# A change to a kernel

A Trainium2 kernel in raw Bass for eight cores. Each change is traced through the code before it is run; then its result is given, and at the end why.

## The inputs

From the reference program:

~~~python
D_MODEL = 1024
BATCH = 1
SEQ = 2048
DEPTH = 1
D_CONV = D_MODEL
CONV_WIDTH = 3
HEAD_DIM = 64
N_HEADS = D_MODEL // HEAD_DIM
N_KV_HEADS = 2
GROUP = N_HEADS // N_KV_HEADS
D_ATTN = N_HEADS * HEAD_DIM
D_KV = N_KV_HEADS * HEAD_DIM
WINDOW = 128
BLOCK = WINDOW
ROPE_THETA = 10000.0
RMS_EPS = 1e-6
SPLITS = (D_CONV, D_CONV, D_CONV, D_CONV, D_ATTN, D_KV, D_KV, D_ATTN, D_MODEL, D_MODEL)
D_IN = int(sum(SPLITS))
SPLIT_IDX = [int(s) for s in np.cumsum(SPLITS)[:-1]]
kernel_name = "hybrid_shortconv_swa_sink_gated_merge"
_drawn_inputs = setup_inputs
def setup_inputs(seed: int = 0) -> dict:
    key = jax.random.key(seed)
    ks = jax.random.split(key, 10)
    f32 = jnp.float32
    x = jax.random.normal(ks[0], (BATCH, SEQ, D_MODEL), f32)
    g_pre = 1.0 + 0.05 * jax.random.normal(ks[1], (DEPTH, D_MODEL), f32)
    g_post = 1.0 + 0.05 * jax.random.normal(ks[2], (DEPTH, D_MODEL), f32)
    w_in = jax.random.normal(ks[3], (DEPTH, D_MODEL, D_IN), f32) * D_MODEL ** -0.5
    w_conv = jax.random.normal(ks[4], (DEPTH, CONV_WIDTH, D_CONV), f32) * CONV_WIDTH ** -0.5
    sinks = 0.5 * jax.random.normal(ks[5], (DEPTH, N_HEADS), f32)
    w_proj_conv = jax.random.normal(ks[6], (DEPTH, D_CONV, D_MODEL), f32) * D_CONV ** -0.5
    w_proj_attn = jax.random.normal(ks[7], (DEPTH, D_ATTN, D_MODEL), f32) * D_ATTN ** -0.5
    w_out = jax.random.normal(ks[8], (DEPTH, D_MODEL, D_MODEL), f32) * D_MODEL ** -0.5
    return {"x": x, "g_pre": g_pre, "g_post": g_post, "w_in": w_in, "w_conv": w_conv,
            "sinks": sinks, "w_proj_conv": w_proj_conv, "w_proj_attn": w_proj_attn, "w_out": w_out}
def setup_inputs(seed=0):
    import zlib
    import numpy as np
    out = dict(_drawn_inputs(seed))
    spreads = {}
    factors = {'sinks': 8.0}
    for name, (base, spread) in spreads.items():
        noise = np.random.default_rng([zlib.crc32(name.encode()), seed]).standard_normal(out[name].shape)
        drawn = base * np.exp(spread * noise) if base else spread * noise
        out[name] = __import__('jax').numpy.asarray(drawn.astype(out[name].dtype))
    for name, factor in factors.items():
        out[name] = (out[name] * factor).astype(out[name].dtype)
    return out
~~~

## The kernel

This version passes the check below. Parts that the changes do not touch are left out, as marked.

~~~python
from contextlib import ExitStack
import numpy as np
import concourse.bass as bass
from concourse import mybir
F32 = mybir.dt.float32
F32R = mybir.dt.float32r
ACT = mybir.ActivationFunctionType
ALU = mybir.AluOpType
P = 128
CORES = 8
SEQ, D = 2048, 1024
KT = D // P
T = SEQ // CORES
TT = T // P
HALO = P
TILES = TT + 1
HEADS, HD, KVH = 16, 64, 2
UNIT_HEADS = 4
BLOCKS = TT
STEPS = HEADS // UNIT_HEADS * BLOCKS
EPS = 1e-6
MASKED = -1e30
TAPS = 3
HALF = 512
COLS = 1024
KV, Q, CONV, ZA, GATES, YAB, Y, UNITS = 0, 2, 10, 42, 50, 66, 82, 90
SLABS = KT // 2
Y_ORDER = [(0, 0), (0, 1), (1, 0), (1, 1), (0, 2), (0, 3), (1, 2), (1, 3)]
RAW_PAIRS = 3
BUFS = 5
AHEAD = 4
RING = 4
USE_KV, USE_Q = 0, TILES
USE_CONV = USE_Q + 2 * TT
USE_ZA = USE_CONV + 4 * KT
USE_GATES = USE_ZA + KT // 2
USE_YAB = USE_GATES + 4 * TT
USE_MERGED = USE_YAB + 4 * TT
def scores_after(step):
    return CONV + 2 + 4 * step
def build(nc, x, weights, g_pre, g_post, w_conv, sinks, tables, masks, out):
    ctx = ExitStack()
    with ctx:
        def sbuf(name, shape, dtype=F32):
            return ctx.enter_context(nc.sbuf_tensor(name, shape, dtype))
        def sem(name):
            return ctx.enter_context(nc.semaphore(name))
        def f32(ap):
            return ap.bitcast(F32)
# ... lines 50 to 56 left out
        kk = sbuf("kk", [P, KVH, 2, HALO + T], F32R)
        vv = sbuf("vv", [P, TILES, KVH, 2 * HD], F32R)
        ua_hi = sbuf("ua_hi", [P, KT, T], F32R)
        ua_lo = sbuf("ua_lo", [P, KT, T], F32R)
        conv = sbuf("conv", [P, KT, T])
        zc = sbuf("zc", [P, KT, T])
        att = sbuf("att", [P, KT, T])
        gates = sbuf("gates", [P, 2, TT, D])
        prob = sbuf("prob", [P, 2, UNIT_HEADS, 2 * P])
        pt_hi = sbuf("pt_hi", [P, 2, UNIT_HEADS, P], F32R)
        pt_lo = sbuf("pt_lo", [P, 2, UNIT_HEADS, P], F32R)
        otmp = sbuf("otmp", [P, 2, P])
        conv_c = sbuf("conv_c", [P, 2, T + 2])
        conv_u = sbuf("conv_u", [P, T + 2])
        conv_y = sbuf("conv_y", [P, T])
        rope = sbuf("rope", [P, TILES, 2, HD])
        mask = sbuf("mask", [P, BLOCKS + 1, 2 * P])
        ident = sbuf("ident", [P, P])
        taps = sbuf("taps", [P, KT, TAPS])
        sink = sbuf("sink", [P, HEADS])
        rowmax = sbuf("rowmax", [P, 2, UNIT_HEADS])
        negmax = sbuf("negmax", [P, 2, UNIT_HEADS])
        sinkd = sbuf("sinkd", [P, 2, UNIT_HEADS])
        rowsum = sbuf("rowsum", [P, 2, UNIT_HEADS])
        denom = sbuf("denom", [P, 2, UNIT_HEADS])
        rden = sbuf("rden", [P, 2, UNIT_HEADS])
        x_mean = sbuf("x_mean", [P, TILES])
        x_rstd = sbuf("x_rstd", [P, TILES])
        y_mean = sbuf("y_mean", [P, 2, TT])
        y_left = sbuf("y_left", [P, TT])
        y_rstd = sbuf("y_rstd", [P, TT])
        eps = sbuf("eps", [P, 1])
        power = sbuf("power", [P, 1])
        gpre_cols = sbuf("gpre_cols", [P, KT])
        carrier = sbuf("carrier", [P, 1])
        flat_gates = gates[:, :, :, :].rearrange("p m t d -> p (m t) d")
        x_normed_rows = flat_gates[:, 0:TILES, :]
        za_sig = gates[:, 1, 1, :].rearrange("p (a n) -> p a n", a=2)
        gpre_wide = prob[:, 0, :, :].rearrange("p h k -> p (h k)").rearrange("p (c n) -> p c n", n=P)
        gpost = prob[:, 1, :, :].rearrange("p h k -> p (h k)")
        halo_rows = zc[:, 0:SLABS, :].rearrange("p a n -> p (a n)")
        y_rows = zc[:, :, :].rearrange("p (t a) n -> p t (a n)", t=TT)
        att_rows = att[:, :, :].rearrange("p (r a) n -> p r (a n)", a=2)
        conv_rows = conv[:, :, :].rearrange("p (r a) n -> p r (a n)", a=2)
        rotated_q = [att_rows[:, 0, :], att_rows[:, 1, :], conv_rows[:, 2, :], conv_rows[:, 3, :]]
        rotated_k, rotate_tmp = att_rows[:, 3, :], att_rows[:, 2, :]
        ub_hi, ub_lo = qu[:, 0:KT, :], qu[:, KT:2 * KT, :]
        m_hi, m_lo = h_hi[:, :, 0:T], h_lo[:, :, 0:T]
        pt_hi_flat, pt_lo_flat = (a[:, :, :, :].rearrange("p s h n -> p (s h n)") for a in (pt_hi, pt_lo))
        zeros = qu[:, 0:2, :]
        def input_rows(t):
            return halo_rows if t == 0 else x_rows[:, t - 1, :]
        ring_ps = ctx.enter_context(nc.psum_tensor("ring_ps", [P, RING, HALF], F32))
        side_ps = ctx.enter_context(nc.psum_tensor("side_ps", [P, 4, HALF], F32))
        s_ps = side_ps[:, 0:2, :].rearrange("p k n -> p (k n)").rearrange("p (h k) -> p h k", h=UNIT_HEADS)
        pt_flat, q_flat, o_flat = side_ps[:, 0:2, :].rearrange("p k n -> p (k n)"), side_ps[:, 2, :], side_ps[:, 3, :]
        pt_ps = pt_flat.rearrange("p (s h n) -> p s h n", s=2, h=UNIT_HEADS)
        q_ps = q_flat.rearrange("p (c n) -> p c n", n=P)
        o_ps = o_flat.rearrange("p (h n) -> p h n", h=UNIT_HEADS)
        k_ps = o_flat[:, 0:TILES * P].rearrange("p (t n) -> p t n", n=P)
        m_ps = [[q_ps, o_ps], [ring_ps[:, (USE_MERGED + t) % RING, :].rearrange("p (c n) -> p c n", n=P)
                               for t in range(TT)]]
        def rows_ps(t):
            first = 2 * (t % 2)
            return side_ps[:, first:first + 2, :].rearrange("p k n -> p (k n)").rearrange("p (c n) -> p c n", n=P)
        gpre = ring_ps[:, RING - 2:RING, :].rearrange("p k n -> p (k n)")
        def bank(use):
            return ring_ps[:, use % RING, :]
        def y_bank(half, t):
            return side_ps[:, TT * half + t, :]
        x_loaded = [sem(f"x_loaded{t}") for t in range(TILES)]
        gpre_loaded = sem("gpre_loaded")
        ident_loaded = sem("ident_loaded")
        consts_loaded = sem("consts_loaded")
        gpost_loaded = sem("gpost_loaded")
        kv_loaded = [sem(f"kv_loaded{i}") for i in range(KV, Q)]
        w_loaded = [sem(f"w_loaded{i}") for i in range(RAW_PAIRS)]
        w_hi_ready = sem("w_hi_ready")
        w_lo_ready = sem("w_lo_ready")
        unit_done = sem("unit_done")
        bank_free = [sem(f"bank_free{i}") for i in range(RING)]
        zeros_set = sem("zeros_set")
        root_consts_set = sem("root_consts_set")
        gpre_widened = sem("gpre_widened")
        gpre_ready = sem("gpre_ready")
        x_mean_ready = sem("x_mean_ready")
        x_rstd_ready = sem("x_rstd_ready")
        x_normed = sem("x_normed")
        h_transposed = sem("h_transposed")
        h_hi_ready = sem("h_hi_ready")
        h_ready = sem("h_ready")
        kv_ready = sem("kv_ready")
        v_hi_ready = sem("v_hi_ready")
        rope_parts = sem("rope_parts")
        roped = sem("roped")
        k_transposed = sem("k_transposed")
        k_hi_ready = sem("k_hi_ready")
        k_ready = sem("k_ready")
        q_transposed = sem("q_transposed")
        q_hi_ready = sem("q_hi_ready")
        q_ready = sem("q_ready")
        scores_ready = sem("scores_ready")
        scores_used = sem("scores_used")
        negmax_ready = sem("negmax_ready")
        exp_done = sem("exp_done")
        denom_ready = sem("denom_ready")
        rden_ready = sem("rden_ready")
        probs_ready = sem("probs_ready")
        pt_transposed = sem("pt_transposed")
        pt_hi_ready = sem("pt_hi_ready")
        pt_lo_ready = sem("pt_lo_ready")
        o_ready = sem("o_ready")
        o_moved = sem("o_moved")
        o_added = sem("o_added")
        conv_c_ready = sem("conv_c_ready")
        tap_done = sem("tap_done")
        conv_gated = sem("conv_gated")
        z_sig = sem("z_sig")
        ua_mixed = sem("ua_mixed")
        ua_hi_ready = sem("ua_hi_ready")
        ua_ready = sem("ua_ready")
        za_sig_ready = sem("za_sig_ready")
        ub_gated = sem("ub_gated")
        ub_hi_ready = sem("ub_hi_ready")
        ub_ready = sem("ub_ready")
        merged = sem("merged")
        m_transposed = sem("m_transposed")
        m_hi_ready = sem("m_hi_ready")
        m_ready = sem("m_ready")
        y_ready = sem("y_ready")
        y_mean_ready = sem("y_mean_ready")
        squares_summed = sem("squares_summed")
        y_left_ready = sem("y_left_ready")
        y_rstd_ready = sem("y_rstd_ready")
        y_gained = sem("y_gained")
        y_summed = sem("y_summed")
        out_stored = sem("out_stored")
        N_CONSTS = 4 * 16
        def token_cols(t):
            return slice(t * P, (t + 1) * P)
        def own_cols(t):
            return slice(HALO + t * P, HALO + (t + 1) * P)
        block = ctx.enter_context(nc.Block())
        @block.sync
        def _(sp):
            def load_pair(pair):
                sp.dma_start(w_raw[:, pair % RAW_PAIRS, :, :], weights[pair].rearrange("p (a n) -> p a n", a=2))\
                    .then_inc(w_loaded[pair % RAW_PAIRS], 16)
            def load_x(t):
                sp.dma_start(input_rows(t), x[t * P:(t + 1) * P, :]).then_inc(x_loaded[t], 16)
            load_x(0)
            sp.dma_start(gpre_cols[:, :], g_pre).then_inc(gpre_loaded, 16)
            sp.dma_start(ident[:, :], masks[:, 0:P]).then_inc(ident_loaded, 16)
            for unit in range(KV, Q):
                sp.dma_start(w_raw[:, 0, unit, :], weights[0, :, unit * COLS:(unit + 1) * COLS])\
                    .then_inc(kv_loaded[unit], 16)
                load_x(unit + 1)
            load_pair(1)
            sp.dma_start(rope[:, :, :, :], tables.rearrange("p (t a d) -> p t a d", t=TILES, a=2))\
                .then_inc(consts_loaded, 16)
            sp.dma_start(mask[:, :, :], masks[:, P:].rearrange("p (b k) -> p b k", b=BLOCKS + 1))\
                .then_inc(consts_loaded, 16)
            sp.dma_start(taps[:, :, :], w_conv).then_inc(consts_loaded, 16)
            sp.dma_start(sink[:, :], sinks.broadcast_to([P, HEADS])).then_inc(consts_loaded, 16)
            load_pair(2)
            for pair in range(RAW_PAIRS, UNITS // 2):
                sp.wait_ge(w_lo_ready, 2 * (pair - RAW_PAIRS) + 2)
                load_pair(pair)
            sp.wait_ge(pt_transposed, STEPS)
            sp.dma_start(gpost, g_post.broadcast_to([P, D])).then_inc(gpost_loaded, 16)
            for t in range(TT):
                for half in range(2):
                    cols = slice(half * HALF, (half + 1) * HALF)
                    sp.wait_ge(y_summed, 2 * t + half + 1)
                    sp.dma_start(out[t * P:(t + 1) * P, cols], y_rows[:, t, cols]).then_inc(out_stored, 16)
            sp.wait_ge(out_stored, TT * 2 * 16)
        @block.tensor
        def _(pe):
            def wait_weights(unit):
                pe.wait_ge(w_lo_ready, unit + 1)
            def parts(unit, k_tiles):
                return [w[:, unit % BUFS, :].rearrange("p (a n) -> p a n", a=k_tiles) for w in (w_hi, w_lo)]
            def wait_bank(use):
                if use >= RING:
                    pe.wait_ge(bank_free[use % RING], use // RING)
            def feature_unit(unit, dst, cols):
                wait_weights(unit)
                hi, lo = parts(unit, KT)
                for kt in range(KT):
                    for n, (w, moving) in enumerate(((lo, h_hi), (hi, h_lo), (hi, h_hi))):
                        ins = nc.tensor.matmul(dst, w[:, kt, :], moving[:, kt, cols],
                                               start=kt == 0 and n == 0, stop=kt == KT - 1 and n == 2)
                ins.then_inc(unit_done, 1)
            def slab(unit, s, t, dst, a_hi, a_lo, cols):
                hi, lo = parts(unit, 2)
                for a in range(2):
                    kt = 2 * s + a
                    for n, (left, w) in enumerate(((a_lo, hi), (a_hi, lo), (a_hi, hi))):
                        ins = nc.tensor.matmul(dst, left[:, kt, cols], w[:, a, :],
                                               start=kt == 0 and n == 0, stop=kt == KT - 1 and n == 2)
                return ins
            def slab_unit(unit, s, use, a_hi, a_lo, cols_of):
                wait_weights(unit)
                for t in range(TT):
                    if s == 0:
                        wait_bank(use + t)
                    ins = slab(unit, s, t, bank(use + t), a_hi, a_lo, cols_of(t))
                ins.then_inc(unit_done, 1)
            def warm_up(count):
                for _ in range(count):
                    nc.tensor.matmul(bank(USE_KV), zeros[:, 0, 0:P], zeros.rearrange("p a n -> p (a n)"),
                                     start=True, stop=True)
            def spread_gain():
                pe.wait_ge(ident_loaded, 16)
                pe.wait_ge(gpre_widened, 1)
                for c in range(KT):
                    ins = nc.tensor.transpose(gpre[:, c * P:(c + 1) * P], gpre_wide[:, c, :], ident[:, :])
                ins.then_inc(gpre_ready, 1)
            def transpose_h(t, half):
                pe.wait_ge(x_normed, 2 * t + half + 1)
                if t >= 2:
                    pe.wait_ge(h_ready, 2 * (t - 2) + half + 1)
                for c in range(half * SLABS, (half + 1) * SLABS):
                    ins = nc.tensor.transpose(rows_ps(t)[:, c, :], x_normed_rows[:, t, c * P:(c + 1) * P], ident[:, :])
                ins.then_inc(h_transposed, 1)
            def kv_tile(t, unit):
                dst = bank(USE_KV + t)[:, 0:2 * KVH * HD]
                hi, lo = parts(unit, SLABS)
                if t == 0:
                    pe.wait_ge(w_hi_ready, unit + 1)
                for left, left_ready in ((h_hi, h_hi_ready), (h_lo, h_ready)):
                    pe.wait_ge(left_ready, 2 * t + unit + 1)
                    for a in range(SLABS):
                        kt = SLABS * unit + a
                        nc.tensor.matmul(dst, left[:, kt, token_cols(t)], hi[:, a, :],
                                         start=left is h_hi and kt == 0, stop=False)
                if t == 0:
                    wait_weights(unit)
                for a in range(SLABS):
                    kt = SLABS * unit + a
                    ins = nc.tensor.matmul(dst, h_hi[:, kt, token_cols(t)], lo[:, a, :],
                                           start=False, stop=kt == KT - 1)
                if unit == Q - 1:
                    ins.then_inc(kv_ready, 1)
                elif t == TILES - 1:
                    ins.then_inc(unit_done, 1)
            def transpose_k():
                pe.wait_ge(roped, TILES)
                for t in range(TILES):
                    ins = nc.tensor.transpose(k_ps[:, t, :], rotated_k[:, token_cols(t)], ident[:, :])
                ins.then_inc(k_transposed, 1)
            def transpose_q(n):
                pe.wait_ge(roped, TILES + n + 1)
                if n > 0:
                    pe.wait_ge(q_ready, n)
                for c in range(HALF // P):
                    ins = nc.tensor.transpose(q_ps[:, c, :], rotated_q[n][:, c * P:(c + 1) * P], ident[:, :])
                ins.then_inc(q_transposed, 1)
# ... lines 315 to 328 left out
            def transpose_p(u):
                pe.wait_ge(probs_ready, u + 1)
                pe.wait_ge(scores_used, min(u + 2, STEPS))
                if u > 0:
                    pe.wait_ge(pt_lo_ready, u)
                for side in range(2):
                    for head in range(UNIT_HEADS):
                        ins = nc.tensor.transpose(pt_ps[:, side, head, :], prob[:, u % 2, head, side * P:(side + 1) * P],
                                                  ident[:, :])
                ins.then_inc(pt_transposed, 1)
            def values(u):
                g, b = divmod(u, BLOCKS)
                pe.wait_ge(pt_lo_ready, u + 1)
                if u == 0:
                    for t in range(TILES):
                        pe.wait_ge(bank_free[(USE_KV + t) % RING], 1)
                if u > 0:
                    pe.wait_ge(o_added, u)
                for n in range(4):
                    side, pt = n // 2, (pt_lo, pt_hi)[n % 2]
                    ins = nc.tensor.matmul(o_flat, vv[:, b + side, g // 2, :],
                                           pt[:, side, :, :].rearrange("p h n -> p (h n)"), start=n == 0, stop=n == 3)
                ins.then_inc(o_ready, 1)
            def attention(unit):
                for u in range(STEPS):
                    behind = unit - scores_after(u)
                    if behind == 6:
                        transpose_p(u)
                    if behind == 9:
                        values(u)
                    if behind == 0:
                        scores(u)
            def transpose_merged(half, t):
                pe.wait_ge(merged, TT * half + t + 1)
                if half == 0 and t == 0:
                    pe.wait_ge(q_ready, 2 * TT)
                if half == 0 and t == 1:
                    pe.wait_ge(o_added, STEPS)
                if half == 1:
                    wait_bank(USE_MERGED + t)
                for c in range(HALF // P):
                    ins = nc.tensor.transpose(m_ps[half][t][:, c, :],
                                              gates[:, 0, t, half * HALF + c * P:half * HALF + (c + 1) * P], ident[:, :])
                ins.then_inc(m_transposed, 1)
            pe.wait_ge(zeros_set, 1)
            warm_up(7)
            spread_gain()
            warm_up(3)
            for half in range(2):
                transpose_h(0, half)
            for t in range(TILES):
                kv_tile(t, 0)
                if t + 1 < TILES:
                    for half in range(2):
                        transpose_h(t + 1, half)
# ... lines 384 to 391 left out
            for unit in range(CONV, ZA):
# ... lines 393 to 395 left out
                before = 2 if which < 2 else 0
                feature_unit(unit, bank(use)[:, 0:T + before], slice(HALO - before, HALO + T))
                if unit in (CONV + 2, CONV + 3):
                    transpose_q(TT + unit - CONV - 2)
                attention(unit)
            for unit in range(ZA, GATES):
                pair, k = divmod(unit - ZA, 2)
                if k == 0:
                    wait_bank(USE_ZA + pair)
                feature_unit(unit, bank(USE_ZA + pair)[:, k * T:(k + 1) * T], slice(HALO, HALO + T))
                attention(unit)
            for unit in range(GATES, YAB):
# ... lines 408 to 419 left out
            def output_slab(unit, t):
                half, s = Y_ORDER[unit - Y]
                return slab(unit, s, t, y_bank(half, t), m_hi, m_lo, token_cols(t))
            for unit in range(Y, UNITS - 2):
# ... lines 424 to 426 left out
                for t in range(TT):
                    ins = output_slab(unit, t)
                    if s == SLABS - 1:
                        ins.then_inc(y_ready, 1)
                if s < SLABS - 1:
                    ins.then_inc(unit_done, 1)
                if unit in (Y + 1, Y + 2):
                    transpose_merged(1, unit - Y - 1)
            for t in range(TT):
                for unit in (UNITS - 2, UNITS - 1):
                    wait_weights(unit)
                    ins = output_slab(unit, t)
                ins.then_inc(y_ready, 1)
        @block.scalar
        def _(act):
            def copy(dst, src):
                return nc.scalar.activation(dst, src, ACT.Copy)
            def weights_hi(unit):
                if unit >= UNITS:
                    return
                pair = unit // 2
                if pair == 0:
                    act.wait_ge(kv_loaded[unit], 16)
                else:
                    act.wait_ge(w_loaded[pair % RAW_PAIRS], 16 * (pair // RAW_PAIRS + (pair % RAW_PAIRS > 0)))
                wait_unit(unit - BUFS)
                copy(w_hi[:, unit % BUFS, :], w_raw[:, pair % RAW_PAIRS, unit % 2, :]).then_inc(w_hi_ready, 1)
            def wait_unit(unit):
                if unit < 0:
                    return
                if unit == Q - 1:
                    act.wait_ge(kv_ready, TILES)
                else:
                    act.wait_ge(unit_done, unit + 1 - (unit > Q - 1))
            def input_squares(t):
                act.wait_ge(x_loaded[t], 16)
                nc.scalar.activation(x_normed_rows[:, t, :], input_rows(t), ACT.Square, scale=D ** -0.5,
                                     accum_out=x_mean[:, t:t + 1]).then_inc(x_mean_ready, 1)
            def input_hi(t, half):
                act.wait_ge(h_transposed, 2 * t + half + 1)
                tiles = slice(half * SLABS, (half + 1) * SLABS)
                copy(h_hi[:, tiles, token_cols(t)], rows_ps(t)[:, tiles, :]).then_inc(h_hi_ready, 1)
            def v_hi(t):
                act.wait_ge(kv_ready, t + 1)
                copy(vv[:, t, :, 0:HD], bank(USE_KV + t)[:, KVH * HD:2 * KVH * HD].rearrange("p (g d) -> p g d", g=KVH))\
                    .then_inc(v_hi_ready, 1)
            def k_hi():
                act.wait_ge(k_transposed, 1)
                for g in range(KVH):
                    for half in range(2):
                        ins = copy(kk[HD * half:HD * (half + 1), g, 0, :].rearrange("p (t n) -> p t n", n=P),
                                   k_ps[HD * g:HD * (g + 1), :, :])
                ins.then_inc(k_hi_ready, 1)
            def q_hi(n):
                half, t = divmod(n, TT)
                act.wait_ge(q_transposed, n + 1)
                first = half * KT
                copy(qu[0:HD, first:first + KT:2, token_cols(t)], q_ps[0:HD, :, :])
                copy(qu[HD:P, first + 1:first + KT:2, token_cols(t)], q_ps[HD:P, :, :]).then_inc(q_hi_ready, 1)
            def exps(u):
                k = u % 2
                act.wait_ge(negmax_ready, u + 1)
                for head in range(UNIT_HEADS):
                    nc.scalar.activation(prob[:, k, head, :], prob[:, k, head, :], ACT.Exp,
                                         bias=negmax[:, k, head:head + 1], accum_out=rowsum[:, k, head:head + 1])
                nc.scalar.activation(sinkd[:, k, :], sinkd[:, k, :], ACT.Exp).then_inc(exp_done, 1)
            def normalise(u):
                k = u % 2
                act.wait_ge(rden_ready, u + 1)
                for head in range(UNIT_HEADS):
                    ins = nc.scalar.activation(prob[:, k, head, :], prob[:, k, head, :], ACT.Copy,
                                               scale=rden[:, k, head:head + 1])
                ins.then_inc(probs_ready, 1)
            def probs_hi(u):
                act.wait_ge(pt_transposed, u + 1)
                if u > 0:
                    act.wait_ge(o_ready, u)
                copy(pt_hi_flat, pt_flat).then_inc(pt_hi_ready, 1)
            def move_o(u):
                act.wait_ge(o_ready, u + 1)
                if u > 0:
                    act.wait_ge(o_added, u)
                copy(otmp[0:HD, :, :], o_ps[HD:P, 0:UNIT_HEADS:2, :])
                copy(otmp[HD:P, :, :], o_ps[0:HD, 1:UNIT_HEADS:2, :]).then_inc(o_moved, 1)
            def conv_evacuate(unit):
                c, which = divmod(unit - CONV, 4)
                use = USE_CONV + unit - CONV
                if which == 0:
                    wait_unit(unit)
                    if c >= 2:
                        act.wait_ge(tap_done, TAPS * (c - 1))
                    copy(conv_c[:, c % 2, :], bank(use)[:, 0:T + 2]).then_inc(bank_free[use % RING], 1)
                if which == 3:
                    wait_unit(unit)
                    copy(zc[:, c, :], bank(use)[:, 0:T]).then_inc(bank_free[use % RING], 1)
            def za_sigmoid(pair):
                wait_unit(ZA + 2 * pair + 1)
                if pair >= 2:
                    act.wait_ge(ub_gated, pair - 1)
                nc.scalar.activation(za_sig[:, pair % 2, :], bank(USE_ZA + pair), ACT.Sigmoid).then_inc(za_sig_ready, 1)
            def attention_hi(pair):
                act.wait_ge(ub_gated, pair + 1)
                copy(ub_hi[:, 2 * pair:2 * pair + 2, :], att[:, 2 * pair:2 * pair + 2, :]).then_inc(ub_hi_ready, 1)
            def z_sigmoid(pair):
                act.wait_ge(conv_gated, 2 * pair + 2)
                nc.scalar.activation(zc[:, 2 * pair:2 * pair + 2, :], zc[:, 2 * pair:2 * pair + 2, :], ACT.Sigmoid)\
                    .then_inc(z_sig, 1)
            def conv_hi(pair):
                act.wait_ge(ua_mixed, pair + 1)
                copy(ua_hi[:, 2 * pair:2 * pair + 2, :], conv[:, 2 * pair:2 * pair + 2, :]).then_inc(ua_hi_ready, 1)
            def gate_sigmoids(group):
                half, m = divmod(group, 2)
                wait_unit(GATES + SLABS * (group + 1) - 1)
                if group == 1:
                    act.wait_ge(ub_gated, SLABS)
                for t in range(TT):
                    use = USE_GATES + TT * group + t
                    nc.scalar.activation(gates[:, m, t, half * HALF:(half + 1) * HALF], bank(use), ACT.Sigmoid)\
                        .then_inc(bank_free[use % RING], 1)
            def merged_hi(half, t):
                act.wait_ge(m_transposed, TT * half + t + 1)
                copy(m_hi[:, half * SLABS:(half + 1) * SLABS, token_cols(t)], m_ps[half][t]).then_inc(m_hi_ready, 1)
            def y_square(half, t):
                n = TT * half + t
                act.wait_ge(y_ready, n + 1)
                nc.scalar.activation(conv_rows[:, n, :], y_bank(half, t), ACT.Square, scale=D ** -0.5,
                                     accum_out=y_mean[:, half, t:t + 1]).then_inc(y_mean_ready, 1)
            input_squares(0)
            weights_hi(0)
            input_squares(1)
            input_hi(0, 0)
            input_hi(0, 1)
            weights_hi(1)
            input_squares(2)
            input_hi(1, 0)
            input_hi(1, 1)
            weights_hi(2)
            input_hi(2, 0)
            input_hi(2, 1)
            for unit in range(3, BUFS):
                weights_hi(unit)
            for t in range(TILES):
                v_hi(t)
            weights_hi(BUFS)
            for now in range(Q, UNITS):
                last = now - 1
                if now in (CONV - 1, CONV):
                    q_hi(now - CONV + 1)
                if now in (CONV + 3, CONV + 4):
                    q_hi(TT + now - CONV - 3)
                for u in range(STEPS):
                    behind = now - scores_after(u)
                    if behind == 4:
                        normalise(u)
                    if behind == 7:
                        probs_hi(u)
                if CONV <= last < ZA:
                    conv_evacuate(last)
                if ZA <= last < GATES and (last - ZA) % 2 == 1:
                    za_sigmoid((last - ZA) // 2)
                if GATES <= last < YAB and (last - GATES) % SLABS == SLABS - 1:
                    gate_sigmoids((last - GATES) // SLABS)
                if now in (Y + 2, Y + 3):
                    merged_hi(1, now - Y - 2)
                weights_hi(now + AHEAD)
                if now == Q + 3:
                    k_hi()
                for u in range(STEPS):
                    behind = now - scores_after(u)
                    if behind == 10:
                        move_o(u)
                    if behind == 2:
                        exps(u)
                if ZA + 3 <= now < GATES + 3 and (now - ZA) % 2 == 1:
                    attention_hi((now - ZA - 3) // 2)
                if GATES + 1 <= now < GATES + 1 + SLABS:
                    z_sigmoid(now - GATES - 1)
                if GATES + 2 <= now < GATES + 2 + SLABS:
                    conv_hi(now - GATES - 2)
                if now in (YAB + 2 * SLABS + 1, YAB + 2 * SLABS + 2):
                    merged_hi(0, now - YAB - 2 * SLABS - 1)
# ... lines 608 to 611 left out
        def _(dve):
            def mult(dst, a, b):
                return nc.vector.tensor_tensor(dst, a, b, ALU.mult)
            def minus(dst, a, b):
                return nc.vector.tensor_tensor(dst, a, b, ALU.subtract)
            def weights_lo(unit):
                if unit >= UNITS:
                    return
                dve.wait_ge(w_hi_ready, unit + 1)
                minus(w_lo[:, unit % BUFS, :], w_raw[:, unit // 2 % RAW_PAIRS, unit % 2, :],
                      f32(w_hi[:, unit % BUFS, :])).then_inc(w_lo_ready, 1)
            def wait_unit(unit):
                dve.wait_ge(unit_done, unit + 1 - (unit > Q - 1))
            def input_norm(t):
                dve.wait_ge(x_rstd_ready, t + 1)
                for half in range(2):
                    cols = slice(half * HALF, (half + 1) * HALF)
                    nc.vector.scalar_tensor_tensor(x_normed_rows[:, t, cols], input_rows(t)[:, cols],
                                                   x_rstd[:, t:t + 1], gpre[:, cols], ALU.mult, ALU.mult)\
                        .then_inc(x_normed, 1)
            def input_lo(t, half):
                dve.wait_ge(h_hi_ready, 2 * t + half + 1)
                tiles = slice(half * SLABS, (half + 1) * SLABS)
                minus(h_lo[:, tiles, token_cols(t)], rows_ps(t)[:, tiles, :], f32(h_hi[:, tiles, token_cols(t)]))\
                    .then_inc(h_ready, 1)
            def rotate(src, heads, t, dst, tmp, release):
                dst, tmp = (a.rearrange("p (h d) -> p h d", h=heads) for a in (dst, tmp))
                low, high = slice(0, HD // 2), slice(HD // 2, HD)
                def table(which, dims):
                    return rope[:, t, which, dims].unsqueeze(1).broadcast_to([P, heads, dims.stop - dims.start])
                mult(dst, src, table(0, slice(0, HD)))
                mult(tmp[:, :, low], src[:, :, high], table(1, low))
                mult(tmp[:, :, high], src[:, :, low], table(1, high)).then_inc(release, 1)
                return dst, tmp
            def k_and_v(t):
                dve.wait_ge(v_hi_ready, t + 1)
                both = bank(USE_KV + t)[:, 0:2 * KVH * HD].rearrange("p (m g d) -> p m g d", m=2, g=KVH)
                dst, tmp = rotate(both[:, 0, :, :], KVH, t, rotated_k[:, token_cols(t)], rotate_tmp[:, token_cols(t)],
                                  rope_parts)
                dve.wait_ge(rope_parts, t + 1)
                nc.vector.tensor_add(dst, dst, tmp).then_inc(roped, 1)
                minus(vv[:, t, :, HD:2 * HD], both[:, 1, :, :], f32(vv[:, t, :, 0:HD]))\
                    .then_inc(bank_free[(USE_KV + t) % RING], 1)
            def rotate_q(n):
                half, t = divmod(n, TT)
                use = USE_Q + n
                wait_unit(Q + SLABS * (half + 1) - 1)
                dve.wait_ge(roped, TILES + n)
                dst, tmp = rotate(bank(use).rearrange("p (h d) -> p h d", d=HD), HEADS // 2, 1 + t,
                                  rotated_q[n], rotate_tmp, bank_free[use % RING])
                dve.wait_ge(bank_free[use % RING], use // RING + 1)
                nc.vector.tensor_add(dst, dst, tmp).then_inc(roped, 1)
            def k_lo():
                dve.wait_ge(k_hi_ready, 1)
                for g in range(KVH):
                    own = slice(HD * g, HD * (g + 1))
                    for half in range(2):
                        ins = minus(kk[HD * half:HD * (half + 1), g, 1, :].rearrange("p (t n) -> p t n", n=P),
                                    k_ps[own, :, :], f32(kk[own, g, 0, :]).rearrange("p (t n) -> p t n", n=P))
                ins.then_inc(k_ready, 1)
            def q_lo(n):
                half, t = divmod(n, TT)
                dve.wait_ge(q_hi_ready, n + 1)
                even, odd = slice(half * KT, half * KT + KT, 2), slice(half * KT + 1, half * KT + KT, 2)
                minus(qu[HD:P, even, token_cols(t)], q_ps[0:HD, :, :], f32(qu[0:HD, even, token_cols(t)]))
                minus(qu[0:HD, odd, token_cols(t)], q_ps[HD:P, :, :], f32(qu[HD:P, odd, token_cols(t)]))\
                    .then_inc(q_ready, 1)
            def scale_scores(u):
# ... lines 680 to 684 left out
                for head in range(UNIT_HEADS):
                    n = UNIT_HEADS * g + head
                    ins = nc.vector.tensor_tensor_reduce(
                        out=prob[:, k, head, :], in0=s_ps[:, head, :], in1=mask[:, b, :],
                        scale=HD ** -0.5, scalar=sink[:, n:n + 1], op0=ALU.add, op1=ALU.max,
                        accum_out=rowmax[:, k, head:head + 1])
                ins.then_inc(scores_used, 1)
                dve.wait_ge(scores_used, u + 1)
                minus(sinkd[:, k, :], sink[:, UNIT_HEADS * g:UNIT_HEADS * (g + 1)], rowmax[:, k, :])
                nc.vector.tensor_scalar(negmax[:, k, :], rowmax[:, k, :], -1.0, None, ALU.mult).then_inc(negmax_ready, 1)
            def denominators(u):
                k = u % 2
                dve.wait_ge(exp_done, u + 1)
                nc.vector.tensor_add(denom[:, k, :], rowsum[:, k, :], sinkd[:, k, :]).then_inc(denom_ready, 1)
                dve.wait_ge(denom_ready, u + 1)
                nc.vector.reciprocal(rden[:, k, :], denom[:, k, :]).then_inc(rden_ready, 1)
            def probs_lo(u):
                dve.wait_ge(pt_hi_ready, u + 1)
                minus(pt_lo_flat, pt_flat, f32(pt_hi_flat)).then_inc(pt_lo_ready, 1)
            def add_o(u):
                g, b = divmod(u, BLOCKS)
                dve.wait_ge(o_moved, u + 1)
                tiles, cols = slice(2 * g, 2 * g + 2), token_cols(b)
                nc.vector.tensor_add(att[0:HD, tiles, cols], o_ps[0:HD, 0:UNIT_HEADS:2, :], otmp[0:HD, :, :])
                nc.vector.tensor_add(att[HD:P, tiles, cols], o_ps[HD:P, 1:UNIT_HEADS:2, :], otmp[HD:P, :, :])\
                    .then_inc(o_added, 1)
            def conv_step(unit):
# ... lines 712 to 714 left out
                if which == 1:
# ... lines 716 to 718 left out
                    dve.wait_ge(free, use // RING + 1)
                    nc.vector.tensor_scalar(conv_y[:, :], conv_u[:, 0:T], taps[:, c, 0:1], None, ALU.mult)\
                        .then_inc(tap_done, 1)
                    for tap in range(1, TAPS):
                        dve.wait_ge(tap_done, TAPS * c + tap)
                        nc.vector.scalar_tensor_tensor(conv_y[:, :], conv_u[:, tap:tap + T], taps[:, c, tap:tap + 1],
                                                       conv_y[:, :], ALU.mult, ALU.add).then_inc(tap_done, 1)
                if which == 2:
                    wait_unit(unit)
# ... lines 728 to 733 left out
            def conv_mix(pair):
                tiles = slice(2 * pair, 2 * pair + 2)
                dve.wait_ge(z_sig, pair + 1)
                mult(conv[:, tiles, :], conv[:, tiles, :], zc[:, tiles, :]).then_inc(ua_mixed, 1)
            def conv_lo(pair):
                tiles = slice(2 * pair, 2 * pair + 2)
                dve.wait_ge(ua_hi_ready, pair + 1)
                minus(ua_lo[:, tiles, :], conv[:, tiles, :], f32(ua_hi[:, tiles, :])).then_inc(ua_ready, 1)
            def attention_gate(pair):
                use, tiles = USE_ZA + pair, slice(2 * pair, 2 * pair + 2)
                dve.wait_ge(za_sig_ready, pair + 1)
                silu = za_sig[:, pair % 2, :]
                mult(silu, bank(use), silu).then_inc(bank_free[use % RING], 1)
                dve.wait_ge(bank_free[use % RING], use // RING + 1)
                dve.wait_ge(o_added, BLOCKS * (pair + 1))
                mult(att[:, tiles, :], att[:, tiles, :], silu.rearrange("p (a n) -> p a n", a=2)).then_inc(ub_gated, 1)
            def attention_lo(pair):
                tiles = slice(2 * pair, 2 * pair + 2)
                dve.wait_ge(ub_hi_ready, pair + 1)
                minus(ub_lo[:, tiles, :], att[:, tiles, :], f32(ub_hi[:, tiles, :])).then_inc(ub_ready, 1)
            def merge(group):
                half, m = divmod(group, 2)
                cols = slice(half * HALF, (half + 1) * HALF)
                wait_unit(YAB + SLABS * (group + 1) - 1)
                for t in range(TT):
                    use = USE_YAB + TT * group + t
                    gate = gates[:, m, t, cols]
                    mult(gate, bank(use), gate).then_inc(bank_free[use % RING], 1)
                if m == 1:
                    for t in range(TT):
                        use = USE_YAB + TT * group + t
                        dve.wait_ge(bank_free[use % RING], use // RING + 1)
                        nc.vector.tensor_add(gates[:, 0, t, cols], gates[:, 0, t, cols], gates[:, 1, t, cols])\
                            .then_inc(merged, 1)
            def merged_lo(half, t):
                tiles = slice(half * SLABS, (half + 1) * SLABS)
                dve.wait_ge(m_hi_ready, TT * half + t + 1)
                minus(m_lo[:, tiles, token_cols(t)], m_ps[half][t], f32(m_hi[:, tiles, token_cols(t)]))\
                    .then_inc(m_ready, 1)
            def y_gain(half, t):
                cols = slice(half * HALF, (half + 1) * HALF)
                dve.wait_ge(y_mean_ready, TT * half + t + 1)
                mult(y_rows[:, t, cols], y_bank(half, t), gpost[:, cols]).then_inc(y_gained, 1)
            def y_finish(t, half):
                cols = slice(half * HALF, (half + 1) * HALF)
                dve.wait_ge(y_rstd_ready, t + 1)
                dve.wait_ge(y_gained, TT * half + t + 1)
                nc.vector.scalar_tensor_tensor(y_rows[:, t, cols], y_rows[:, t, cols], y_rstd[:, t:t + 1],
                                               x_rows[:, t, cols], ALU.mult, ALU.add).then_inc(y_summed, 1)
            nc.vector.memset(zeros.bitcast(F32), 0.0).then_inc(zeros_set, 1)
            dve.wait_ge(gpre_loaded, 16)
            nc.vector.tensor_copy(gpre_wide, gpre_cols[:, :].unsqueeze(2).broadcast_to([P, KT, P]))\
                .then_inc(gpre_widened, 1)
            dve.wait_ge(gpre_ready, 1)
            for t in range(TILES):
                input_norm(t)
                for half in range(2):
                    input_lo(t, half)
                weights_lo(t)
            dve.wait_ge(consts_loaded, N_CONSTS)
            for t in range(TILES):
                k_and_v(t)
                weights_lo(TILES + t)
            for now in range(Q, UNITS):
                last = now - 1
                if now in (CONV - 1, CONV):
                    q_lo(now - CONV + 1)
                if now in (CONV + 3, CONV + 4):
                    q_lo(TT + now - CONV - 3)
                for u in range(STEPS):
                    if now - scores_after(u) == 7:
                        probs_lo(u)
                if now in (Y + 2, Y + 3):
                    merged_lo(1, now - Y - 2)
                weights_lo(now + AHEAD)
                if last in (Q + SLABS - 1, Q + 2 * SLABS - 1):
                    for t in range(TT):
                        rotate_q(TT * ((last - Q) // SLABS) + t)
                if now == Q + 3:
                    k_lo()
                if CONV <= last < ZA:
                    conv_step(last)
                for u in range(STEPS):
                    behind = now - scores_after(u)
                    if behind == 3:
                        denominators(u)
                    if behind == 10:
                        add_o(u)
                for u in range(STEPS):
                    behind = now - scores_after(u)
                    if behind == 1:
                        scale_scores(u)
                if ZA <= last < GATES and (last - ZA) % 2 == 1:
                    attention_gate((last - ZA) // 2)
                if ZA + 3 <= now < GATES + 3 and (now - ZA) % 2 == 1:
                    attention_lo((now - ZA - 3) // 2)
                if GATES + 1 <= now < GATES + 1 + SLABS:
                    conv_mix(now - GATES - 1)
                if GATES + 2 <= now < GATES + 2 + SLABS:
                    conv_lo(now - GATES - 2)
                if YAB <= last < Y and (last - YAB) % SLABS == SLABS - 1:
                    merge((last - YAB) // SLABS)
                if now in (YAB + 2 * SLABS + 1, YAB + 2 * SLABS + 2):
                    merged_lo(0, now - YAB - 2 * SLABS - 1)
            dve.wait_ge(gpost_loaded, 16)
            for t in range(TT):
                y_gain(0, t)
            for t in range(TT):
                y_gain(1, t)
                y_finish(t, 0)
                y_finish(t, 1)
        @block.gpsimd
        def _(pool):
            def inverse_root(count, dst, mean, rest, ready):
                nc.gpsimd.tensor_tensor(dst, mean, rest, ALU.add).then_inc(squares_summed, 1)
                pool.wait_ge(squares_summed, count)
                nc.gpsimd.tensor_tensor(dst, dst, power[:, :], ALU.pow).then_inc(ready, 1)
            def output_left(t):
                col = slice(t, t + 1)
                pool.wait_ge(y_mean_ready, t + 1)
                nc.gpsimd.tensor_tensor(y_left[:, col], y_mean[:, 0, col], eps[:, :], ALU.add)\
                    .then_inc(y_left_ready, 1)
            nc.gpsimd.memset(power[:, :], -0.5)
            nc.gpsimd.memset(eps[:, :], EPS).then_inc(root_consts_set, 1)
            pool.wait_ge(root_consts_set, 1)
            for t in range(TILES):
                pool.wait_ge(x_mean_ready, t + 1)
                inverse_root(t + 1, x_rstd[:, t:t + 1], x_mean[:, t:t + 1], eps[:, :], x_rstd_ready)
            for t in range(TT):
                output_left(t)
            for t in range(TT):
                pool.wait_ge(y_left_ready, t + 1)
                pool.wait_ge(y_mean_ready, TT + t + 1)
                inverse_root(TILES + t + 1, y_rstd[:, t:t + 1], y_mean[:, 1, t:t + 1], y_left[:, t:t + 1], y_rstd_ready)
def weight_units(w_in, w_proj_conv, w_proj_attn, w_out):
    widths = (D, D, D, D, D, KVH * HD, KVH * HD, D, D, D)
    ends = np.cumsum(widths)
    xc, bg, cg, zc, q, k, v, za, ga, gb = (w_in[:, e - w:e] for e, w in zip(ends, widths))
    def tiles(w, k_tiles):
        return w.reshape(KT // k_tiles, k_tiles, P, w.shape[1]).transpose(0, 2, 1, 3).reshape(KT // k_tiles, P, COLS)
    def halves(*ws):
        return [tiles(w[:, half * HALF:(half + 1) * HALF], 2) for half in range(2) for w in ws]
    units = [tiles(np.concatenate([k, v], axis=1), SLABS)] + halves(q)
    for c in range(KT):
        units += [tiles(w[:, c * P:(c + 1) * P], KT) for w in (cg, xc, bg, zc)]
    units += [tiles(za[:, c * P:(c + 1) * P], KT) for c in range(KT)]
    units += halves(ga, gb) + halves(w_proj_conv, w_proj_attn)
    left, right = halves(w_out)
    units.append(np.stack([(left, right)[half][s] for half, s in Y_ORDER]))
    units = np.concatenate(units)
    return np.ascontiguousarray(units.reshape(UNITS // 2, 2, P, COLS).transpose(0, 2, 1, 3)
                                .reshape(UNITS // 2, P, 2 * COLS))
def rope_tables(core):
    inv = (10000.0 ** (-np.arange(0, HD, 2, dtype=np.float32) / np.float32(HD))).astype(np.float32)
    positions = np.arange(core * T - HALO, (core + 1) * T).astype(np.float32)
    angle = (positions[:, None] * inv[None, :]).astype(np.float32).astype(np.float64)
    cos, sin = np.cos(angle), np.sin(angle)
    both = np.concatenate([cos, cos, -sin, sin], axis=1).astype(np.float32)
    return np.ascontiguousarray(both.reshape(TILES, P, 2 * 2 * HD // 2).transpose(1, 0, 2).reshape(P, -1))
def mask_table(core):
    qi, kj = np.arange(P)[:, None], np.arange(P)[None, :]
    previous = np.where(kj > qi, 0.0, MASKED)
    own = np.where(kj <= qi, 0.0, MASKED)
    first = np.full((P, P), MASKED) if core == 0 else previous
    sides = (previous.T == 0, own.T == 0)
    return np.concatenate([np.eye(P), first, own, previous, own, *sides], axis=1).astype(np.float32)
def kernel(x, g_pre, g_post, w_in, w_conv, sinks, w_proj_conv, w_proj_attn, w_out):
# ... lines 901 to 913 left out
    args = [nc.dram_tensor(name, a.shape, F32, kind="ExternalInput").ap() for name, a in per_core[0].items()]
    out = nc.dram_tensor("out", (T, D), F32, kind="ExternalOutput").ap()
# ... lines 916 to 919 left out
~~~

## The check

Each version is built for the chip and then run in the instruction-level simulator with its race detector on. The run must end, and the outputs must be finite and agree with the reference within bounds. A version can fail by a data race, a semaphore race, a deadlock, NaN or inf, wrong values, a read of memory that it has not written, or a refusal by the build. The simulator fills memory that was never written with NaN and refuses most reads of bytes that still belong to an earlier tile.

## Change 1, to the kernel above

~~~diff
--- before.py
+++ after.py
@@ -85,8 +85,6 @@
         y_mean = sbuf("y_mean", [P, 2, TT])
         y_left = sbuf("y_left", [P, TT])
         y_rstd = sbuf("y_rstd", [P, TT])
-        eps = sbuf("eps", [P, 1])
-        power = sbuf("power", [P, 1])
         gpre_cols = sbuf("gpre_cols", [P, KT])
         carrier = sbuf("carrier", [P, 1])
         flat_gates = gates[:, :, :, :].rearrange("p m t d -> p (m t) d")
@@ -136,7 +134,6 @@
         unit_done = sem("unit_done")
         bank_free = [sem(f"bank_free{i}") for i in range(RING)]
         zeros_set = sem("zeros_set")
-        root_consts_set = sem("root_consts_set")
         gpre_widened = sem("gpre_widened")
         gpre_ready = sem("gpre_ready")
         x_mean_ready = sem("x_mean_ready")
@@ -185,7 +182,6 @@
         m_ready = sem("m_ready")
         y_ready = sem("y_ready")
         y_mean_ready = sem("y_mean_ready")
-        squares_summed = sem("squares_summed")
         y_left_ready = sem("y_left_ready")
         y_rstd_ready = sem("y_rstd_ready")
         y_gained = sem("y_gained")
@@ -772,7 +768,7 @@
                     .then_inc(m_ready, 1)
             def y_gain(half, t):
                 cols = slice(half * HALF, (half + 1) * HALF)
-                dve.wait_ge(y_mean_ready, TT * half + t + 1)
+                dve.wait_ge(y_ready, TT * half + t + 1)
                 mult(y_rows[:, t, cols], y_bank(half, t), gpost[:, cols]).then_inc(y_gained, 1)
             def y_finish(t, half):
                 cols = slice(half * HALF, (half + 1) * HALF)
@@ -844,27 +840,19 @@
                 y_finish(t, 1)
         @block.gpsimd
         def _(pool):
-            def inverse_root(count, dst, mean, rest, ready):
-                nc.gpsimd.tensor_tensor(dst, mean, rest, ALU.add).then_inc(squares_summed, 1)
-                pool.wait_ge(squares_summed, count)
-                nc.gpsimd.tensor_tensor(dst, dst, power[:, :], ALU.pow).then_inc(ready, 1)
-            def output_left(t):
-                col = slice(t, t + 1)
-                pool.wait_ge(y_mean_ready, t + 1)
-                nc.gpsimd.tensor_tensor(y_left[:, col], y_mean[:, 0, col], eps[:, :], ALU.add)\
-                    .then_inc(y_left_ready, 1)
-            nc.gpsimd.memset(power[:, :], -0.5)
-            nc.gpsimd.memset(eps[:, :], EPS).then_inc(root_consts_set, 1)
-            pool.wait_ge(root_consts_set, 1)
+            def inverse_root(dst, mean, rest, ready):
+                nc.gpsimd.tensor_scalar(dst, mean, rest, -0.5, ALU.add, ALU.pow).then_inc(ready, 1)
             for t in range(TILES):
                 pool.wait_ge(x_mean_ready, t + 1)
-                inverse_root(t + 1, x_rstd[:, t:t + 1], x_mean[:, t:t + 1], eps[:, :], x_rstd_ready)
+                inverse_root(x_rstd[:, t:t + 1], x_mean[:, t:t + 1], EPS, x_rstd_ready)
             for t in range(TT):
-                output_left(t)
+                pool.wait_ge(y_mean_ready, t + 1)
+                nc.gpsimd.tensor_scalar(y_left[:, t:t + 1], y_mean[:, 0, t:t + 1], EPS, None, ALU.add)\
+                    .then_inc(y_left_ready, 1)
             for t in range(TT):
                 pool.wait_ge(y_left_ready, t + 1)
                 pool.wait_ge(y_mean_ready, TT + t + 1)
-                inverse_root(TILES + t + 1, y_rstd[:, t:t + 1], y_mean[:, 1, t:t + 1], y_left[:, t:t + 1], y_rstd_ready)
+                inverse_root(y_rstd[:, t:t + 1], y_mean[:, 1, t:t + 1], y_left[:, t:t + 1], y_rstd_ready)
 def weight_units(w_in, w_proj_conv, w_proj_attn, w_out):
     widths = (D, D, D, D, D, KVH * HD, KVH * HD, D, D, D)
     ends = np.cumsum(widths)
~~~

### Trace

1. The diff, hunk by hunk.
 - SBUF: `eps` and `power`, each `[P, 1]`, are removed.
 - Semaphores: `root_consts_set` is removed.
 - Semaphores: `squares_summed` is removed.
 - `y_gain` on VectorE: its wait changes from `y_mean_ready` to `y_ready`, same count `TT * half + t + 1`. It touches `side_ps` banks 0 to 3, `y_rows` and `gpost`.
 - GpSimd block: `inverse_root` becomes one `tensor_scalar` (add, then pow -0.5). `output_left` becomes an inline `tensor_scalar` with immediate `EPS`. The two memsets and the waits on `root_consts_set` and `squares_summed` go.

2. Removed names. Does a printed line still use `eps`, `power`, `root_consts_set` or `squares_summed`? Their printed users were all in the GpSimd block, and the new block names none of them. Lines 608 to 611, the tail of the ScalarE stream and the head of the VectorE one, are left out, as are 50 to 56; nothing printed suggests a use there. Space shrinks by two one-column tensors.

3. New GpSimd operands. `tensor_scalar(dst, mean, rest, -0.5, ALU.add, ALU.pow)` has `mean` as `x_mean[:, t:t+1]`, in SBUF, shape `[P, 1]`. For the x case `rest` is the immediate `EPS`. For the y case it is `y_left[:, t:t+1]`, an fp32 `[P, 1]` per-partition scalar beside an immediate. No operand is in PSUM, which GpSimd cannot reach. The old code already used `ALU.pow` on this engine. The value is `(mean + rest) ** -0.5`, the same formula.

4. Waits removed with the GpSimd lines. The old pair stored `dst`, waited, then read `dst`; the fused form has no intermediate in SBUF, so `squares_summed` guarded nothing that remains. The constants are immediates, so `root_consts_set` guarded nothing that remains either. For x: t = 0, 1, 2 wait `x_mean_ready` 1, 2, 3, then each write one column of `x_rstd` and raise `x_rstd_ready` to 1, 2, 3, which `input_norm` awaits.

5. GpSimd, y side. The first loop waits `y_mean_ready` 1 then 2, and writes `y_left` columns 0 and 1, with `y_left_ready` 1 and 2. The second waits `y_left_ready >= t + 1` before it reads that column, so the same-engine read after write is covered by a semaphore. It also waits `y_mean_ready` 3 then 4. Each producer index `TT * half + t + 1` matches provided the unseen tail calls `y_square` in the order n = 0 to 3; the counts of the old code rested on the same order. This part closes.

6. Does `y_ready` in `y_gain` count correctly? `Y_ORDER` has eight entries. In the loop over `Y` to `UNITS - 3`, index 5 is (0, 3), where `s == SLABS - 1`: t = 0 and 1 raise `y_ready` to 1 and 2. The final loop takes units `UNITS - 2` and `UNITS - 1`, which are (1, 2) and (1, 3), for t = 0, giving 3, then for t = 1, giving 4. So `y_ready >= TT * half + t + 1` means that bank `TT * half + t` is finished. The matmul that increments is the last into that bank, and TensorE is its only incrementer; the read after the PE write is ordered.

7. Other bytes `y_gain` touches. `y_rows` is `zc`; its last printed user is `conv_mix`, on VectorE itself, whose `ua_mixed` is awaited by `conv_hi`, whose `ua_hi_ready` VectorE awaits in `conv_lo`, long before. `gpost` is awaited with `gpost_loaded >= 16`. `y_square` writes `conv_rows[:, n, :]`, a different tensor from `zc`. No SBUF overlap arises between the two.

8. What else did the old wait hold? `y_square(half, t)` on ScalarE does `act.wait_ge(y_ready, n + 1)` and reads `y_bank(half, t)`, then increments `y_mean_ready`. The old `dve.wait_ge(y_mean_ready, TT * half + t + 1)` therefore began VectorE's read of that bank only once ScalarE's read had completed. Now both engines wait for the same event. Is there any other line that orders them?

9. First trip, half 0, t = 0, n = 0. ScalarE: `y_ready >= 1`, then `Square` over all 128 partitions of `side_ps` bank 0, 512 columns. VectorE: `gpost_loaded >= 16`, `y_ready >= 1`, then `mult` of the same 512 columns of bank 0. `gpost_loaded` follows `pt_transposed >= STEPS`, which is attention work and says nothing about `y_square`. VectorE's last work before this is `merged_lo(1, 1)` at `now == Y + 3`; its `weights_lo(now + AHEAD)` calls return early once `now + AHEAD >= UNITS`. So VectorE normally sits at this wait before unit Y + 5 ends, and is released with ScalarE.

10. Middle and last trips. For half 0, t = 1 (bank 1) both wait for 2. For half 1, t = 0 (bank 2) both wait for 3; `y_gain(1, 0)` precedes `y_finish(0, 0)`, so no `y_rstd_ready` wait has yet held VectorE back. For half 1, t = 1 (bank 3), `y_finish(0, 0)` comes first and waits `y_rstd_ready >= 1`, which needs `y_mean_ready >= 3`; that means `y_square(1, 0)` is done, not `y_square(1, 1)`. All four banks are unordered between the two engines.

11. Do two reads matter? The Trainium skill's page "PSUM — Partial Sum Buffer" states that two different engines on one bank and one 32-partition quadrant at once collide, ScalarE-read against VectorE-read included, with an error and mostly wrong data. Both accesses cover all four quadrants. The printed code elsewhere orders such pairs: `attention_gate` awaits `za_sig_ready`, `k_and_v` awaits `v_hi_ready`, `add_o` awaits `o_moved`.

12. Weighing. The GpSimd rewrite holds, and bytes and counts are right. The fault expected first is the unordered ScalarE and VectorE access to `side_ps` bank 0 after `y_ready` reaches 1, a PSUM bank conflict with overlap on practically any schedule. The remaining doubt is whether the detector reports read against read; if it does not, the values would agree. The forecast is a race on the PSUM bank.

Verdict before the run: it fails with a data race (chance of passing: 23 in 100).

### Result

The version was refused by the build.

~~~text
AssertionError: tensor_scalar on nc.gpsimd: op0=add and op1=pow must each be one of bypass, add, subtract, mult, max, min, is_equal, is_gt, is_ge, is_le, is_lt, the Pool engine's TENSOR_SCALAR op set (neuron-cc: NCC_IXCG966 "Instruction engine check failed (Pool)"; a bit-vector op pair is a Vector-engine-only form there, NCC_IBIR766). not_equal and the bit-vector ops run on nc.vector.tensor_scalar; divide, pow, mod and abs_max on neither engine's tensor_scalar
  line 904, in kernel: build(nc, *args, out)
  line 841, in build: @block.gpsimd
  line 847, in _: inverse_root(x_rstd[:, t:t + 1], x_mean[:, t:t + 1], EPS, x_rstd_ready)
  line 844, in inverse_root: nc.gpsimd.tensor_scalar(dst, mean, rest, -0.5, ALU.add, ALU.pow).then_inc(ready, 1)
~~~

## Why change 1 failed

Another version passed the same check. Against the failing version (the hunks that bear on the fault; 4 others are left out):

~~~diff
--- before.py
+++ after.py
@@ -85,6 +85,8 @@
         y_mean = sbuf("y_mean", [P, 2, TT])
         y_left = sbuf("y_left", [P, TT])
         y_rstd = sbuf("y_rstd", [P, TT])
+        eps = sbuf("eps", [P, 1])
+        power = sbuf("power", [P, 1])
         gpre_cols = sbuf("gpre_cols", [P, KT])
         carrier = sbuf("carrier", [P, 1])
         flat_gates = gates[:, :, :, :].rearrange("p m t d -> p (m t) d")
@@ -134,6 +136,7 @@
         unit_done = sem("unit_done")
         bank_free = [sem(f"bank_free{i}") for i in range(RING)]
         zeros_set = sem("zeros_set")
+        root_consts_set = sem("root_consts_set")
         gpre_widened = sem("gpre_widened")
         gpre_ready = sem("gpre_ready")
         x_mean_ready = sem("x_mean_ready")
@@ -182,6 +185,7 @@
         m_ready = sem("m_ready")
         y_ready = sem("y_ready")
         y_mean_ready = sem("y_mean_ready")
+        squares_summed = sem("squares_summed")
         y_left_ready = sem("y_left_ready")
         y_rstd_ready = sem("y_rstd_ready")
         y_gained = sem("y_gained")
@@ -840,19 +844,27 @@
                 y_finish(t, 1)
         @block.gpsimd
         def _(pool):
-            def inverse_root(dst, mean, rest, ready):
-                nc.gpsimd.tensor_scalar(dst, mean, rest, -0.5, ALU.add, ALU.pow).then_inc(ready, 1)
+            def inverse_root(count, dst, mean, rest, ready):
+                nc.gpsimd.tensor_tensor(dst, mean, rest, ALU.add).then_inc(squares_summed, 1)
+                pool.wait_ge(squares_summed, count)
+                nc.gpsimd.tensor_tensor(dst, dst, power[:, :], ALU.pow).then_inc(ready, 1)
+            def output_left(t):
+                col = slice(t, t + 1)
+                pool.wait_ge(y_mean_ready, t + 1)
+                nc.gpsimd.tensor_tensor(y_left[:, col], y_mean[:, 0, col], eps[:, :], ALU.add)\
+                    .then_inc(y_left_ready, 1)
+            nc.gpsimd.memset(power[:, :], -0.5)
+            nc.gpsimd.memset(eps[:, :], EPS).then_inc(root_consts_set, 1)
+            pool.wait_ge(root_consts_set, 1)
             for t in range(TILES):
                 pool.wait_ge(x_mean_ready, t + 1)
-                inverse_root(x_rstd[:, t:t + 1], x_mean[:, t:t + 1], EPS, x_rstd_ready)
+                inverse_root(t + 1, x_rstd[:, t:t + 1], x_mean[:, t:t + 1], eps[:, :], x_rstd_ready)
             for t in range(TT):
-                pool.wait_ge(y_mean_ready, t + 1)
-                nc.gpsimd.tensor_scalar(y_left[:, t:t + 1], y_mean[:, 0, t:t + 1], EPS, None, ALU.add)\
-                    .then_inc(y_left_ready, 1)
+                output_left(t)
             for t in range(TT):
                 pool.wait_ge(y_left_ready, t + 1)
                 pool.wait_ge(y_mean_ready, TT + t + 1)
-                inverse_root(y_rstd[:, t:t + 1], y_mean[:, 1, t:t + 1], y_left[:, t:t + 1], y_rstd_ready)
+                inverse_root(TILES + t + 1, y_rstd[:, t:t + 1], y_mean[:, 1, t:t + 1], y_left[:, t:t + 1], y_rstd_ready)
 def weight_units(w_in, w_proj_conv, w_proj_attn, w_out):
     widths = (D, D, D, D, D, KVH * HD, KVH * HD, D, D, D)
     ends = np.cumsum(widths)
~~~

The message names the call `nc.gpsimd.tensor_scalar(dst, mean, rest, -0.5, ALU.add, ALU.pow)` inside `inverse_root`. The rule comes from the message: on the Pool engine each of the two ops of a `tensor_scalar` must be in a fixed set, and `pow` is not in it; it adds that `pow` runs on neither engine's `tensor_scalar`. `add` is in the set, so `ALU.pow` is the offending operand. The first call reached is the x one, with `EPS`; the y call has the same op pair. The build stops there, so the changed wait in `y_gain` was never exercised.

In the passing version the hunk on the GpSimd block restores the two-instruction form: a `tensor_tensor` add, a wait on `squares_summed`, then `tensor_tensor(dst, dst, power[:, :], ALU.pow)`. The hunks that bring back `eps`, `power`, `root_consts_set` and `squares_summed` supply what it uses. This cures the refusal: the same power is computed by an instruction that the builder accepts on that engine.

On a chip. The build refuses this version, so no program exists and nothing reaches a chip.

The trace in hindsight. Step 3 went wrong. It said "The old code already used `ALU.pow` on this engine" and took that as legality. The old line was `nc.gpsimd.tensor_tensor(dst, dst, power[:, :], ALU.pow)`, a different instruction; that each instruction has its own op set was not checked. The printed code hinted at it: a whole column `power`, filled by `nc.gpsimd.memset(power[:, :], -0.5)`, and a separate add existed only to feed a `tensor_tensor`. The exact op set is printed only in the message. Step 12's "The GpSimd rewrite holds" falls with step 3. Step 9 also slips in a detail: `merged_lo(1, 1)` is not VectorE's last work before `y_gain`, since in the same pass, `now == Y + 3`, `weights_lo(now + AHEAD)` follows it with unit `UNITS - 1` and does not return early; the lack of order between the two reads does not rest on this.

The second fault, steps 8 to 11, rests on printed lines: ScalarE's `y_square` and VectorE's `y_gain` both wait only for `y_ready` and read the same bank. It was not run, and whether the detector reports it is open. Whether the passing version has it is not shown: no printed hunk touches `y_gain`, and four hunks are left out.

To carry over. When a change fuses two `tensor_tensor` ops on GpSimd into one `tensor_scalar`, check each ALU op against the set of the new instruction on that engine; `ALU.pow` in `tensor_tensor` does not show that `tensor_scalar` takes it.
